# A change to a kernel

A Trainium2 kernel in raw Bass. Each change is traced through the code before it is run; then its result is given, and at the end why.

## The inputs

From the reference program:

~~~python
D_MODEL = 1024
BATCH = 1
SEQ = 512
DEPTH = 2
GRID_W = 64
CTX_LEN = 256
HEAD_DIM = 64
D_MIX = D_MODEL
D_MLSTM = D_MIX // 2
D_NA = D_MIX - D_MLSTM
H_MLSTM = D_MLSTM // HEAD_DIM
H_NA = D_NA // HEAD_DIM
N_GATE = 4 * H_MLSTM
D_IN = 4 * D_MLSTM + 3 * D_NA + N_GATE
MLSTM_CHUNK = 64
NA_ROWS_MAX = 8
NA_COLS = 16
D_FF = 4 * D_MODEL
N_MOD = 6
ROPE_BASE = 10000.0
EPS = 1e-6
F_BIAS_LO = 3.0
F_BIAS_HI = 6.0
N_A_LAYERS = DEPTH // 2
N_B_LAYERS = DEPTH - N_A_LAYERS
LRU_WIDTH = D_MODEL
LRU_BLOCKS = 8
LRU_BLOCK_W = LRU_WIDTH // LRU_BLOCKS
CONV_WIDTH = 4
LRU_C = 8.0
HEAD_DIM_2 = 128
Q_HEADS = D_MODEL // HEAD_DIM_2
KV_HEADS = 2
Q_PER_KV = Q_HEADS // KV_HEADS
DILATION_GROUPS = ((128, 1), (512, 4), (2048, 16))
N_GROUPS = len(DILATION_GROUPS)
ATT_BLOCK = 128
ROPE_DIM = HEAD_DIM_2 // 4
ROPE_THETA = 500000.0
FFN_HIDDEN = -(-8 * D_MODEL // (3 * 256)) * 256
NEG_INF = -1e30
_drawn_inputs = setup_inputs
def setup_inputs(seed=0):
    out = dict(first_inputs(seed))
    for name, value in second_inputs(seed + 1).items():
        if name != "x":
            out[name + "_2"] = value
    return out
def setup_inputs(seed=0):
    import zlib
    import numpy as np
    out = dict(_drawn_inputs(seed))
    spreads = {}
    factors = {'norm1_g': 4.801,
     'mlstm_norm_g': 8.0,
     'rpb': 8.0,
     'norm2_g': 3.442,
     'a_gate_a_b_2': 8.0,
     'a_gate_x_b_2': 8.0,
     'kv_norm_2': 5.385,
     'k_norm_2': 8.0,
     'b_norm_2': 8.0,
     'b_q_norm_2': 8.0,
     'b_ffn_norm_2': 7.402}
    for name, (base, spread) in spreads.items():
        noise = np.random.default_rng([zlib.crc32(name.encode()), seed]).standard_normal(out[name].shape)
        drawn = base * np.exp(spread * noise) if base else spread * noise
        out[name] = jnp.asarray(drawn.astype(out[name].dtype))
    for name, factor in factors.items():
        out[name] = (out[name] * factor).astype(out[name].dtype)
    return out
~~~

## The kernel

This version passes the check below. Parts that the changes do not touch are left out, as marked.

~~~python
from contextlib import ExitStack
from dataclasses import dataclass
import numpy as np
import concourse.bass as bass
from concourse import mybir
F32 = mybir.dt.float32
I32 = mybir.dt.int32
ALU = mybir.AluOpType
ACT = mybir.ActivationFunctionType
AX_X = mybir.AxisListType.X
P = 128
D = 1024
DT = D // P
SEQ, CTX = 512, 256
TOK = CTX + SEQ
CT, XT, TT = CTX // P, SEQ // P, TOK // P
DEPTH = 2
HD = 64
# ... lines 19 to 21 left out
ROWS, COLS, WIN = 8, 64, 16
# ... lines 23 to 34 left out
RING = 3
MOD_RING = 3
MOD_TILES = 48
MOD_FIRST = 16
SLOT = 8 * 256
VEC = {}
def _place_vectors():
    at = 0
# ... lines 43 to 46 left out
        VEC[name] = (at, n)
        at += n
    return at
NVEC = _place_vectors()
CON = {"ident": 0, "perm": 128, "cos": 256, "sin": 768, "colmask": 1280, "sign2": 1408, "invf": 1440, "tri": 1441}
NCON = 1697
# ... lines 53 to 92 left out
class Walk:
    def __init__(self):
        self.slot = self.unit = self.fast = 0
    def arrived(self):
# ... lines 97 to 101 left out
class Own:
# ... lines 103 to 107 left out
    def wait(self):
        if self.n:
            self.eng.wait_ge(self.sem, self.n)
def build(nc, xin, wall, wada, cvec, wgate, wlru, vec, bgate, con, mask2, rpb, pos, out, negd):
    with ExitStack() as ctx:
# ... lines 113 to 118 left out
        X_ = sb("X", DT * TOK)
        H_ = sb("H", DT * TOK)
        ring = sb("ring", RING * SLOT)
        B_ = sb("big", 24832)
        S_ = sb("scratch", 4864)
        con_s = sb("con", NCON)
        ones = sb("ones", 32)
        wx = sb("wx", 2 * TOK)
        vec_s = sb("vec", NVEC)
        bg = sb("bg", DEPTH)
        mods = [sb(f"mod{l}", 48 * 2) for l in range(DEPTH)]
        a1 = [sb(f"a1_{l}", 16) for l in range(DEPTH)]
        a2 = [sb(f"a2_{l}", 16) for l in range(DEPTH)]
        g_sq = sb("g_sq", 16)
        half_b = sb("half_b", 16)
        sums = sb("mod_sums", 48 * 2)
# ... lines 135 to 137 left out
        small = sb("small", 512)
# ... lines 139 to 142 left out
        psum = ctx.enter_context(nc.psum_tensor("psum", [P, 8 * 512], F32))
        X = X_[:].rearrange("p (k t) -> p k t", k=DT)
        H = H_[:].rearrange("p (k t) -> p k t", k=DT)
# ... lines 146 to 153 left out
        def bank(b, n=512, parts=P):
            return psum[0:parts, b * 512:b * 512 + n]
        def v(name, k=0, n=1):
            return vec_s[:, VEC[name][0] + k:VEC[name][0] + k + n]
# ... lines 158 to 167 left out
        VM = region(12288, TT, NH, HD + 1)
        OM = region(15408, TT, 512)
        VN = region(18480, TT, 512)
        HS = region(21552, 4, TT, P)
# ... lines 172 to 188 left out
        ROT = [B_[0:ROPE2, 16384 + 512 * i:16896 + 512 * i] for i in range(3)]
        GB = [B_[:, 20504 + 512 * b:21016 + 512 * b] for b in range(2)]
        HKP = region(18432, DT, SEQ)
        Y2 = region(18432, DIL, D)
        M2 = B_[:, 22528:22528 + NMASK2]
        WB = [a.rearrange("p (i d t) -> p i d t", i=2, d=2) for a in
              (S_[:, 1792:3328], S_[:, 3328:4864], B_[:, 18480:20016], B_[:, 20016:21552])]
        QW = [a.rearrange("p (d t) -> p d t", d=2) for a in (wx[:, 0:768], wx[:, 768:1536], S_[:, 0:768], S_[:, 768:1536])]
        VW = S_[:, 0:1560].rearrange("p (t i w) -> p t i w", t=TT, i=2)
# ... lines 198 to 203 stand in the diff
        cb_sig = S_[:, 0:2 * D]
        wg = S_[:, 3840:4864]
        bias_b = [S_[:, b * 1024:(b + 1) * 1024] for b in range(4)]
        Ssb = [S_[:, 1792 + b * 768:1792 + (b + 1) * 768] for b in range(2)]
        PTs = [S_[:, 3328 + b * 768:3328 + (b + 1) * 768] for b in range(2)]
        T2 = [S_[:, b * 512:(b + 1) * 512] for b in range(4)]
        KSQ = [S_[:, 2816 + b * 512:3328 + b * 512] for b in range(4)] + [S_[:, 0:512], B_[:, 24320:24832]]
        QSQ = [B_[:, 18432 + b * 512:18944 + b * 512] for b in range(8)]
        arrived = [sem(f"slot_arrived{r}") for r in range(RING)]
        half_done = sem("half_done")
        acc_free = [sem(f"acc_free{p}") for p in range(2)]
        consts_in = sem("consts_in")
        x_in = [sem(f"x_in{g}") for g in range(4)]
        bias_in = [sem(f"bias_in{b}") for b in range(4)]
        wg_in = sem("wg_in")
# ... lines 219 to 221 left out
        first_in = [sem(f"first_in{g}") for g in range(4)]
        mod_in = [[sem(f"mod_in{q}_{r}") for r in range((MOD_RING, 4)[q])] for q in range(2)]
        mod_used = sem("mod_used")
        cb_in = sem("cb_in")
        opening_acts = sem("opening_acts")
        sq_done = sem("sq_done")
        sums_made = sem("sums_made")
# ... lines 229 to 233 left out
        rstd_ready = sem("rstd_ready")
        scaled_done = sem("scaled_done")
        h_ready = sem("h_ready")
        gates_mm = sem("gates_mm")
# ... lines 238 to 246 left out
        ones_set = sem("ones_set")
# ... lines 248 to 305 left out
        lam_abs = sem("lam_abs")
# ... lines 307 to 370 left out
        sq_sum = [S_[:, 384 * a:384 * (a + 1)] for a in range(2)]
# ... lines 372 to 376 left out
        CHUNKS = [range(TT), range(CT, TT)]
        LAYER_UNITS, LAYER_SLOTS = 32, 50
        NA_FIRST, KEYS_TURN, STATES, UNITS_FROM = 14, (35, 36, 37), (38, 39, 41, 42), 44
# ... lines 380 to 388 stand in the diff
        def rotated(r):
            return KM[:, r, CTX:TOK] if r < 4 else QM[:, r - 4, CTX:TOK]
        def unit_parts(l, u):
            tl = chunk_group(l, u % 2)
            return u // 2, tl, len(tl) * P, tl[0] * P
# ... lines 394 to 434 left out
            return (2, 5)[f // 2], f % 2
        NA0 = [0, len(na_units(0)), len(na_units(0)) + len(na_units(1))]
        NORMS = [True, True, True] + [False] * 5
# ... lines 438 to 451 stand in the diff
                    h = 2 * p + i
                    sp.dma_start(WB[u % 4][:, i, :, 0:n], negd[0:2, h:h + 1, t0:t0 + n].rearrange("d o t -> o d t")
                                 .to_broadcast([P, 2, n])).then_inc(w_in[u % 4], 16)
            def load_query_weights(l, u):
                p, tl, n, t0 = unit_parts(l, u)
                for i in range(2):
                    h = 2 * p + i
                    sp.dma_start(QW[u % 4][64 * i:64 * i + 64, :, 0:n], negd[2:4, h:h + 1, t0:t0 + n].rearrange("d o t -> o d t")
                                 .to_broadcast([64, 2, n])).then_inc(qw_in[u % 4], 16)
            def recurrence_loads(l, s):
                if s == 5:
                    sp.wait_ge(gate_e, l + 1)
                    for i in range(2):
                        sp.dma_start(negd[2 * i:2 * i + 2].rearrange("d r t -> (d r) t"), rows[i]).then_inc(rows_out, 16)
                elif s == 12:
                    sp.wait_ge(rows_out, 32 * (l + 1))
                    sp.wait_ge(nO, NA0[l + 1])
# ... lines 469 to 474 left out
                elif s == 13:
                    sp.wait_ge(delta_done, 4 * l + 4)
                    load_query_weights(l, 2)
                    load_query_weights(l, 3)
                elif s == 14:
                    for u in range(4, 8):
                        sp.wait_ge(pv_done, 8 * l + u - 3)
# ... lines 482 to 484 left out
            for n in range(N_SLOTS):
                r = n % RING
                if n >= RING:
                    if n - RING in FAST:
                        sp.wait_ge(prod[4], FAST[n - RING] + 1)
# ... lines 490 to 495 stand in the diff
                    for i in range(mod_at, min(mod_at + (4 if n == 21 else 2), MOD_TILES)):
                        if i >= 4:
                            sp.wait_ge(mod_used, MOD_TILES - MOD_FIRST + i - 3)
                        sp.dma_start(mod_ring[1][i % 4], wada[MOD_TILES + i]).then_inc(mod_in[1][i % 4], 16)
                        mod_at = i + 1
            assert mod_at == MOD_TILES
            for p in range(2):
                sp.wait_ge(acc_free[p], N_UNITS // 2)
            sp.wait_ge(c21_done, N_FAST)
            sp.dma_start(out, X[:, :, CTX:TOK]).then_inc(out_done, 16)
            sp.wait_ge(out_done, 16)
        @block.tensor
        def _(pe):
            w = Walk()
            def slot_cols(r, k, c, n):
                at = r * SLOT + k * 256 + c
                return ring[:, at:at + n]
            def wait_slot():
                r, n = w.arrived()
                pe.wait_ge(arrived[r], n)
# ... lines 516 to 523 left out
            def project(rhs_x, rhs_c=None, normed=None, after=None, middle=None):
                r = wait_slot()
                for f in range(2):
                    wait_acc()
                    for k in range(8):
                        if normed is not None and f == 0:
                            pe.wait_ge(h_ready, normed + k + 1)
                        mm = pe.matmul(acc(w.unit), slot_cols(r, k, f * P, P), rhs_x(k), start=k == 0, stop=k == 7)
                        if k == (3 if rhs_c is None else 5) and middle is not None:
                            middle(f)
                    if rhs_c is not None:
                        wait_ctx()
                        for k in range(8):
                            mm = pe.matmul(acc_ctx(w.unit), slot_cols(r, k, f * P, P), rhs_c(k), start=k == 0, stop=k == 7)
                    mm.then_inc(half_done, 1)
                    w.unit += 1
                    if after is not None:
                        after(f)
                w.slot += 1
            def fast_stage(st, y_ready=None, between=lambda x, i: None):
# ... lines 544 to 546 left out
                def product(x, i, b, cols, rhs, start, ready=None):
# ... lines 548 to 550 left out
                    for k in range(kt):
# ... lines 552 to 555 left out
                        mm = pe.matmul(fast_bank(st, q, b), lhsT, rhs(k), start=start and k == 0, stop=k == kt - 1,
                                       skip_group_check=True)
# ... lines 558 to 626 left out
            def project_tokens(lhs, with_ctx, after=None, middle=None):
                r = wait_slot()
                for f in range(2):
# ... lines 630 to 641 left out
                    mm.then_inc(half_done, 1)
                    w.unit += 1
                    if after is not None:
                        after(f)
                w.slot += 1
            def norm(n):
                tl = tiles(NORMS[n])
                def column(t, squares, first):
# ... lines 650 to 661 stand in the diff
                            column(t + 8, sq_sum2[a][:, j * P:(j + 1) * P], False)
                    pe.wait_ge(last_squared, n)
                    for t, a, j in sum_tiles(n):
                        if a == 0:
                            mm = column(t, sq_part[0][:, j * P:(j + 1) * P], False)
                            if n == 4:
                                mm = column(t + 8, sq_part[2][:, j * P:(j + 1) * P], False)
                mm.then_inc(ssq_ready, 1)
                pe.wait_ge(diag_done, n + 1)
                for r in range(2 if n == 4 else 1):
                    for t in tl:
                        b, at = (5, t * P) if t < CT else (4 + r, (t - CT) * P)
                        c = 6 + t + 46 * r
                        mm = pe.matmul(psum[:, b * 512 + at:b * 512 + at + P], small[:, c:c + 1].to_broadcast([P, P]), ident,
                                       start=True, stop=True)
                mm.then_inc(rstd_ready, 1)
            def x_of(buf):
                return lambda k: buf[:, k, CTX:TOK]
            def c_of(buf):
                return lambda k: buf[:, k, 0:CTX]
            def gates(l):
                pe.wait_ge(wg_in, 16 * (l + 1))
                for k in range(8):
                    lhsT = wg[:, k * P:(k + 1) * P]
# ... lines 686 to 691 stand in the diff
                    for t in range(TT):
                        pe.transpose(psum[:, b * 512 + t * 64:b * 512 + (t + 1) * 64], src[:, t * P:(t + 1) * P],
                                     ident[0:64, 0:64])
                for p in range(4):
                    for d in range(2):
                        at, r = 3 * 512 + 384 + (2 * p + d) * TT, 32 * d + 2 * p
                        for i in range(2):
                            mm = pe.matmul(psum[64 * i:64 * i + 64, at:at + TT], ident[0:64, r + i:r + i + 1].to_broadcast([64, 64]),
                                           small[0:64, 108:114], start=True, stop=True, skip_group_check=True)
                mm.then_inc(gates_T, 1)
            def rope(l, r):
# ... lines 703 to 707 left out
                pe.matmul(bank(7), perm, rotated(r), start=True, stop=True).then_inc(rope_mm, 1)
# ... lines 709 to 752 left out
            def unit_scores(l, u):
                p, tl, _, _ = unit_parts(l, u)
# ... lines 755 to 765 left out
            def unit_outputs(l, u):
                p, tl, _, _ = unit_parts(l, u)
# ... lines 768 to 994 left out
            def turn_y(srcs, with_ctx, ready=None):
                for i, src in enumerate(srcs):
# ... lines 997 to 999 left out
                    for t in [*range(CT, TT), *(range(CT) if with_ctx else [])]:
                        if t == 0:
                            wait_ctx()
                        to = acc_ctx(w.unit)[:, t * P:(t + 1) * P] if t < CT else acc(w.unit)[:, (t - CT) * P:(t - CT + 1) * P]
                        mm = pe.transpose(to, src(t), ident)
# ... lines 1005 to 1016 stand in the diff
                        mixer_point(l, 4 * s + 2 * f + 1)
                    if s in (8, 9, 12, 13):
# ... lines 1019 to 1025 stand in the diff
                       lambda i: pe.wait_ge(hs_ready, 2 * l + i // 2 + 1))
                for p in range(2):
                    pe.wait_ge(acc_free[p], w.unit // 2)
                pe.wait_ge(num_read, 8 * l + 8)
                pe.wait_ge(nY, NA0[l + 1])
                fast_stage(Y[l], lambda h, k: None)
                norm(2 * l + 1)
# ... lines 1033 to 1043 left out
            for s in range(8):
                project(xq, normed=32 if s == 0 else None,
                        after=lambda f, s=s: lru_gates(2 * s + f - 1) if 1 <= 2 * s + f <= DT else None)
# ... lines 1047 to 1082 left out
            for s in range(3):
                if s == 1:
                    pe.wait_ge(h_ready, 8 * 8)
                project(xq if s == 0 else lambda k: HKP[:, k, :], normed=48 if s == 0 else None,
                        after=sums_between(0) if s == 2 else None)
# ... lines 1088 to 1112 left out
        def _(act):
# ... lines 1114 to 1116 left out
            def copy_unit(dst, scale, with_ctx, columns):
# ... lines 1118 to 1120 left out
                to, src = dst[:, CTX:TOK], acc(w.unit)
                if columns:
                    to, src = by_column(to), by_row(src)
# ... lines 1124 to 1190 left out
            def std(n):
                act.wait_ge(ssq_ready, n + 1)
                t = 0 if NORMS[n] else CT
                act.activation(small[:, t:TT], psum[:, 3072 + t:3072 + TT], ACT.Sqrt, bias=eps_t[:, 0:1],
                               scale=1.0 / D).then_inc(std_done, 1)
                if n == 4:
                    act.wait_ge(std2_in, 1)
                    act.activation(small[:, 64 + t:64 + TT], small[:, 58 + t:58 + TT], ACT.Sqrt, bias=eps_t[:, 0:1],
                                   scale=1.0 / D).then_inc(std_done, 1)
# ... lines 1200 to 1210 left out
            def na_exps(l, u):
                units, u0 = na_units(l), NA0[l]
                p, q = units[u]
                for i in range(2):
# ... lines 1215 to 1218 left out
                    for t in range(CT if q == "c" else 1):
                        x = SX[u % 2][:, i, t * CTX:(t + 1) * CTX] if q == "c" else SX[u % 2][:, i, :]
                        c = 4 * (u % 2) + 2 * i + t
                        ins = act.activation(x, x, ACT.Exp, bias=small[:, 192 + c:193 + c], scale=-1.0,
# ... lines 1223 to 1230 left out
            def na_out(l, u):
# ... lines 1232 to 1234 left out
                src = psum[:, 3584 + 256 * (u % 2):3840 + 256 * (u % 2)]
# ... lines 1236 to 1240 left out
                for at, n, c in NA_COLUMNS[q]:
                    ins = act.activation(y[:, :, c:c + n // ROWS], by_column(src[:, at:at + n]), ACT.Copy)
# ... lines 1243 to 1247 left out
            def ln_root(l, g):
                n = 4 * len(CHUNKS[l])
                act.wait_ge(ln_var, 2 * l + g + 1)
                act.activation(small[:, 144 + n * g:144 + n * (g + 1)], small[:, 96 + n * g:96 + n * (g + 1)], ACT.Sqrt,
                               bias=eps_t[:, 0:1], scale=1.0 / HD).then_inc(ln_std, 1)
# ... lines 1253 to 1257 left out
            def key_copy(l, r):
# ... lines 1259 to 1261 left out
                if r == 2 and l == 0:
                    act.wait_ge(mod_used, MOD_TILES - MOD_FIRST)
                act.activation(KT[:, 2 * r:2 * r + 2, :], psum[:, 1536:2560].rearrange("p (t c) -> p t c", t=2), ACT.Copy)\
                   .then_inc(kv_copied, 1)
            def unit_exps(l, u):
                p, tl, _, _ = unit_parts(l, u)
                act.wait_ge(w_tri, 8 * l + u + 1)
                for i in range(2):
                    for n, t in enumerate(tl):
                        for d in range(2):
                            x, c = WB[u % 4][:, i, d, n * P:(n + 1) * P], t * 64 + 32 * d + 2 * p + i
                            ins = act.activation(x, x, ACT.Exp, bias=aT[:, c:c + 1])
                    ins.then_inc(w_exp, 1)
            def gate_columns(l):
# ... lines 1276 to 1279 left out
                act.activation(wsT[:], bank(7, TT * 64), ACT.Copy).then_inc(gates_Ts, 1)
            def gate_rows(l):
                act.wait_ge(gates_mm, l + 1)
                for g in range(2):
                    at = slice(64 * g, 64 * g + 64)
                    act.activation(rows[g][:, CTX:TOK], bank(4)[at, :], ACT.Identity, bias=bg[at, l:l + 1])
                    ins = act.activation(rows[g][:, 0:CTX], bank(5, CTX)[at, :], ACT.Identity, bias=bg[at, l:l + 1])
                ins.then_inc(gates_copied, 1)
                act.wait_ge(gate_abs, l + 1)
                act.activation(rows[3], rows[2], ACT.Exp, scale=-1.0).then_inc(gate_exp, 1)
            def gate_exps(l):
# ... lines 1291 to 1293 left out
                act.activation(rows[2], rows[2], ACT.Exp)
                act.activation(small[0:64, 108:114], small[0:64, 108:114], ACT.Exp).then_inc(gate_e, 1)
            def mixer_point(l, pt):
                k, n, u = pt - NA_FIRST, len(na_units(l)), pt - UNITS_FROM + 1
                if pt in (11, 12):
                    value_copy(l, pt - 11, 0)
                    value_copy(l, pt - 11, 1)
                if pt == 12:
# ... lines 1302 to 1307 stand in the diff
                    value_copy(l, (pt - 19) // 2, 0)
                if k % 2 == 0 and 4 <= k <= n + 2:
                    na_out(l, k - 4)
# ... lines 1311 to 1325 left out
            def dilated_attention():
# ... lines 1327 to 1331 left out
                def turned(u):
# ... lines 1333 to 1335 left out
                    act.activation(PTs[u % 2][:, 0:512], bank(4), ACT.Copy).then_inc(aPTs, 1)
# ... lines 1337 to 1346 left out
            def turned_y(n0, n, scale, with_ctx, dst):
                for i in range(n):
                    act.wait_ge(yT_ready, n0 + i + 1)
                    if with_ctx:
                        act.activation(H[:, i, 0:CTX], acc_ctx(w.unit), ACT.Copy, scale=scale(i))
# ... lines 1352 to 1365 stand in the diff
                for p in range(2):
                    if l:
# ... lines 1368 to 1376 stand in the diff
                for s in range(14):
                    for f in range(2):
                        mixer_point(l, 4 * s + 2 * f)
                        if l == 0 and s == 10 and f == 0:
                            act.wait_ge(mod_used, MOD_TILES - MOD_FIRST)
                        if s in (8, 9, 12, 13):
                            def dst(t, n, s=s):
# ... lines 1384 to 1388 left out
                            copy_tokens(f, dst, ACT.Copy if s < 10 else ACT.Tanh, 1.0 if s < 10 else 0.5, ctx_on or s < 10)
                        else:
                            buf, at = ((QN, 0), (KN, 0), (VF, 0), (QN, 2), (KN, 2), (VF, 2), (KM, 0), (KM, 2), None, None,
                                       (QM, 0), (QM, 2))[s]
                            query = s in (0, 3, 10, 11)
# ... lines 1394 to 1400 stand in the diff
                std(2 * l + 1)
                shifts(2 * l + 1, 24)
                fast_stage(MLP[l])
            act.dma_start(LW.rearrange("p k g c -> p (k g c)"), wlru).then_inc(lru_w_in, 16)
            std(4)
            def lru_tile(i):
# ... lines 1407 to 1409 left out
                act.activation(LU[:, i, :], bank(b + 1), ACT.Tanh, bias=half_b[:, 8 + i:9 + i], scale=0.5).then_inc(lru_sig, 1)
# ... lines 1411 to 1415 left out
                act.activation(T2[i % 4], LA[:, i, :], ACT.Tanh, bias=back, scale=back).then_inc(lru_exp, 1)
# ... lines 1417 to 1420 left out
            def gelu_tanh(i):
                act.wait_ge(gelu_in, i + 1)
                act.activation(GB[i % 2], GB[i % 2], ACT.Tanh, scale=GELU_C).then_inc(gelu_sig, 1)
            for u in range(2 * DT):
                half(u % 2)
                src = acc(w.unit)
# ... lines 1427 to 1430 left out
                else:
# ... lines 1432 to 1435 left out
                    act.activation(GB[i % 2], src, ACT.Square, scale=0.044715 ** 0.5).then_inc(acc_free[w.unit % 2], 1)
# ... lines 1437 to 1451 left out
            def head_tile(i, f):
                half(f)
                act.activation(K2[:, i, :], acc(w.unit), ACT.Copy, scale=v("k_norm", i // 2)).then_inc(head_copied, 1)
# ... lines 1455 to 1497 left out
        def _(dve):
# ... lines 1499 to 1505 left out
            def step(ins):
                own(ins)
                own.wait()
            def log_sigmoid(dst, x, e, t, z2, p):
                step(dve.tensor_scalar(t, e, 2.0, None, ALU.add))
                step(dve.reciprocal(t, t))
                step(dve.tensor_tensor(e, e, t, ALU.mult))
                step(dve.tensor_tensor(z2, e, e, ALU.mult))
                step(dve.tensor_scalar(p, z2, 1.0 / 17, None, ALU.mult))
                for odd in (15, 13, 11, 9, 7, 5, 3):
                    step(dve.scalar_tensor_tensor(p, p, 1.0 / odd, z2, ALU.add, ALU.mult))
                step(dve.scalar_tensor_tensor(p, p, 1.0, e, ALU.add, ALU.mult))
                step(dve.tensor_scalar(t, x, 0.0, None, ALU.min))
                step(dve.scalar_tensor_tensor(dst, p, -2.0, t, ALU.mult, ALU.add))
            def mod_tile(w_tile, r, junk):
                if own.n > 1:
                    dve.wait_ge(dve_own, own.n - 1)
                for j, out in ((0, junk), (1, w_tile)):
                    own(dve.scalar_tensor_tensor(out, w_tile, 1.0, cb[:, j * D:(j + 1) * D], ALU.mult,
                                                 ALU.mult, accum_out=sums[:, 2 * r + j:2 * r + j + 1]))
# ... lines 1526 to 1532 left out
            def read_modulation(l, r0, r1):
                own.wait()
                m = mods[l][:].rearrange("p (r j) -> p r j", j=2)
                step(dve.tensor_tensor(m[:, r0:r1, :], sums[:].rearrange("p (r j) -> p r j", j=2)[:, r0:r1, :],
                                       v(f"b_ada{l}", r0, r1 - r0).unsqueeze(2).to_broadcast([P, r1 - r0, 2]), ALU.add))
                for a, row, g in ((a1[l], 8, f"norm1_{l}"), (a2[l], 32, f"norm2_{l}")):
                    if r0 <= row < r1:
                        step(dve.scalar_tensor_tensor(a[:].rearrange("p (r j) -> p r j", j=2), m[:, row:row + 8, :], 1.0,
                                                      v(g, 0, 8).unsqueeze(2).to_broadcast([P, 8, 2]), ALU.add, ALU.mult))
# ... lines 1542 to 1555 left out
            def norm(n, gain):
                if n:
                    inverse(n)
                dve.wait_ge(rstd_ready, n + 1)
                for k in range(DT):
                    if n < 4:
                        a = gain
                        if NORMS[n]:
                            dve.scalar_tensor_tensor(H[:, k, 0:CTX], X[:, k, 0:CTX], a[:, 2 * k + 1:2 * k + 2],
                                                     bank(5, CTX), ALU.mult, ALU.mult)
                        dve.scalar_tensor_tensor(H[:, k, CTX:TOK], X[:, k, CTX:TOK], a[:, 2 * k:2 * k + 1], bank(4),
                                                 ALU.mult, ALU.mult).then_inc(scaled_done, 1)
                    else:
                        g = g_sq[:, 8 + k:9 + k] if n == 4 else v(gain, k)
                        dve.scalar_tensor_tensor(H[:, k, CTX:TOK], X[:, k, CTX:TOK], g, bank(4), ALU.mult, ALU.mult)\
                           .then_inc(h_ready, 1)
                if n == 4:
                    own(dve.tensor_copy(rstd_s[:], bank(5)))
                    dve.wait_ge(h_ready, 40)
# ... lines 1575 to 1973 left out
            def dilated_attention():
                def scores(u):
# ... lines 1976 to 1984 left out
                    for i in (1, 2):
                        a = 344 + (i * 8 + h) * 4 + q
                        c0 = 128 + i * P
                        ins = dve.scalar_tensor_tensor(x[:, c0:c0 + P], psum[:, s + c0:s + c0 + P], small[:, a:a + 1],
# ... lines 1989 to 1991 left out
                    ins.then_inc(aRead, 1)
                    own.wait()
# ... lines 1994 to 1999 left out
                def finish(u):
# ... lines 2001 to 2006 left out
                    dve.tensor_scalar(Y2[:, q, h * P:(h + 1) * P], bank(6 + c, P), r, None, ALU.mult).then_inc(aY, 1)
                for u in range(len(ATTN)):
# ... lines 2009 to 2011 left out
                    if u == 3:
                        query_scales(3, 296, 312)
                    if u == 14:
# ... lines 2015 to 2049 stand in the diff
                    mixer_point(l, pt)
                    if ctx_on and pt == 37:
                        read_modulation(0, MOD_FIRST, MOD_TILES)
                ln_scale(l, 1)
# ... lines 2054 to 2072 left out
            def lru_input(i):
# ... lines 2074 to 2076 left out
                dve.scalar_tensor_tensor(XC[:, i, :], LA[:, i, :], 1.0, T2[i % 4], ALU.add, ALU.mult).then_inc(lru_v, 1)
            def gelu_cube(i):
                dve.wait_ge(acc_free[i % 2], (w.unit + DT + i) // 2 + 1)
                dve.scalar_tensor_tensor(GB[i % 2], GB[i % 2], 1.0, GT[:, i, :], ALU.add, ALU.mult).then_inc(gelu_in, 1)
# ... lines 2081 to 2084 left out
            def gated(i):
                dve.wait_ge(gelu_sig, i + 1)
                dve.scalar_tensor_tensor(GT[:, i, :], GB[i % 2], 1.0, GT[:, i, :], ALU.add, ALU.mult).then_inc(gelu_done, 1)
                dve.wait_ge(gelu_done, i + 1)
                own.wait()
# ... lines 2090 to 2103 left out
                    own(dve.scalar_tensor_tensor(x, x, v("final_g", u - 1), rstd_s[:], ALU.mult, ALU.mult))
# ... lines 2105 to 2113 left out
            for k in range(DT):
                dve.scalar_tensor_tensor(phases(HKP[:, k, :]), by_phase(X[:, k, CTX:TOK]), v("kv_norm", k),
                                         by_phase(bank(4)), ALU.mult, ALU.mult).then_inc(h_ready, 1)
            def rotate(i):
# ... lines 2118 to 2123 left out
                dve.tensor_tensor(x, x, t, ALU.add).then_inc(q_roped, 1)
# ... lines 2125 to 2129 left out
            def scale_key(i):
                dve.wait_ge(k_bc, i + 1)
                dve.wait_ge(q_roped, i + 1)
                dve.tensor_tensor(K2[:, i, :], K2[:, i, :], bank(4 + i % 2), ALU.mult).then_inc(k_normed, 1)
            for i in range(4):
                rotate(i)
            dve.wait_ge(half_done, 2 * (w.slot - w.fast + 4))
# ... lines 2137 to 2161 left out
            fast_stage(YB)
            norm(7, "b_ffn")
            mix_hidden_input(SW1)
            fast_stage(SW1)
# ... lines 2166 to 2172 stand in the diff
                    pool.wait_ge(mod_used, used)
                pool.dma_start(mod_ring[q][i % size], wada[tile]).then_inc(mod_in[q][i % size], 16)
            mixes = 0
            def mix_weights(st, after=lambda x: None):
                nonlocal mixes
                for x, (kind, g, s) in enumerate(st.slots()):
                    q, slot = st.q0 + x, st.slot0 + x
                    r, kt = slot % RING, st.k_half(kind, g)
# ... lines 2181 to 2183 left out
                    pool.wait_ge(arrived[r], 16 * (slot // RING + 1))
# ... lines 2185 to 2188 left out
                    if x == 1 and kind == "in":
                        pool.wait_ge(h_ready, st.h0 + DT)
                    if st.kind == "relu" and kind == "out" and s == 1:
                        pool.wait_ge(hid_mid, st.pairs(g))
                    pool.tensor_tensor(s1, a21, a22, ALU.add).then_inc(combo_own, 1)
                    pool.tensor_tensor(s3, a11, a21, ALU.subtract)
                    pool.wait_ge(combo_own, mixes + 1)
                    pool.tensor_tensor(s2, s1, a11, ALU.subtract).then_inc(combo_own, 1)
                    pool.wait_ge(combo_own, mixes + 2)
# ... lines 2198 to 2206 stand in the diff
                    b = bias_b[h % 4].rearrange("p (c r) -> p c r", r=ROWS)
                    pool.tensor_tensor(b, b, colmask.unsqueeze(2).to_broadcast([P, P, ROWS]), ALU.add)\
                        .then_inc(bias_ready, 1)
                def weigh_values(p):
# ... lines 2211 to 2216 left out
                    for d in range(2):
                        ins = pool.tensor_tensor(VW[:, :, :, 65 * d:65 * d + 65], VM[:, :, 2 * p:2 * p + 2, :],
                                                 ws[:, :, d, 2 * p:2 * p + 2].unsqueeze(3).to_broadcast([P, TT, 2, HD + 1]), ALU.mult)
                    ins.then_inc(vw_ready, 1)
                def add_triangles(u):
                    p, tl, n, t0 = unit_parts(l, u)
                    pool.wait_ge(w_in[u % 4], loaded(l, u))
                    for d in range(2):
                        x = WB[u % 4][:, :, d, 0:n].rearrange("p i (t c) -> p i t c", c=P)
                        ins = pool.tensor_tensor(x, x, tri[d].unsqueeze(1).unsqueeze(1).to_broadcast([P, 2, len(tl), P]), ALU.add)
                    ins.then_inc(w_tri, 1)
# ... lines 2228 to 2288 left out
def _constants():
    con = np.zeros((P, NCON), np.float32)
# ... lines 2291 to 2307 left out
    con[m, 1408] = np.where(first, -1.0, 1.0)
# ... lines 2309 to 2331 left out
    wada = f["w_ada"].reshape(DEPTH, D, MOD_TILES, P).transpose(0, 2, 3, 1).reshape(DEPTH * MOD_TILES, P, D)
    wgate = np.zeros((P, DEPTH, 8, 2, 64), np.float32)
    bgate = np.zeros((2, 64, DEPTH), np.float32)
# ... lines 2335 to 2372 left out
    vec = np.zeros((P, NVEC), np.float32)
    for name, (at, n) in VEC.items():
        vec[:, at:at + n] = vecs[name].reshape(n, P).T
    con, mask2 = _constants()
# ... lines 2377 to 2404 left out
~~~

## The check

Each version is built for the chip and then run in the instruction-level simulator with its race detector on. The run must end, and the outputs must be finite and agree with the reference within bounds. A version can fail by a data race, a semaphore race, a deadlock, NaN or inf, wrong values, a read of memory that it has not written, or a refusal by the build. The simulator fills memory that was never written with NaN and refuses most reads of bytes that still belong to an earlier tile. The race detector takes semaphore waits and drains, with what follows from them, as order. Queue order serves between TensorE's matmuls and transposes, except in the row-tile case below; on another engine it does not order a compute instruction's write after an earlier compute instruction's read, whatever the distance. It also counts as data races, when nothing orders them, two engines on one PSUM bank and 32-partition quadrant, reads included; two matmuls from different row tiles of one tiling mode into one bank and quadrant; and two Pool instructions in which different Q7 cores both read or both write the same 16 partitions, the cores being counted from each operand's start partition. A wait on an engine's compute instruction covers its earlier compute instructions. Most reads of SBUF or PSUM bytes last written under another tensor's name are refused, padding included.

## Change 1, to the kernel above

~~~diff
--- before.py
+++ after.py
@@ -198,6 +198,7 @@
         CS = region(9216, 4, 10, HD + 1)
         wsT = num_b
         first_tiles = [B_[:, t * D:(t + 1) * D] for t in range(MOD_FIRST)]
+        rstd_all = S_[:, 1024:1024 + TOK]
         mod_ring = [[B_[:, r * D:(r + 1) * D] for r in range(MOD_RING)],
                     [B_[:, 18432 + r * D:18432 + (r + 1) * D] for r in range(4)]]
         mod_junk = [B_[:, 15408:16432], B_[:, 23600:24624]]
@@ -380,9 +381,13 @@
         def block_unit(l, slot, f):
             u = LAYER_UNITS * l + 2 * slot + f
             return u % 2, u // 2 + 1
+        FIRST_UNITS = 4
         def acc(u, n=512):
-            return bank(u % 2, n)
+            return bank((0, 1, 3, 7)[u] if u < FIRST_UNITS else u % 2, n)
         def acc_ctx(u):
+            if u < FIRST_UNITS:
+                at = (2, 6)[u // 2] * 512 + u % 2 * CTX
+                return psum[:, at:at + CTX]
             return bank(2, CTX)
         def rotation(pt):
             return {27: 0, 29: 1, 31: 2, 33: 3, 42: 4, 44: 5, 46: 6, 48: 7}.get(pt)
@@ -438,14 +443,18 @@
         @block.sync
         def _(sp):
             sp.dma_start(cb[:], cvec.to_broadcast([P, 2 * D])).then_inc(cb_in, 16)
-            for dst, src in ((con_s[:], con), (vec_s[:], vec), (bg[:], bgate)):
-                sp.dma_start(dst, src).then_inc(consts_in, 16)
+            sp.dma_start(vec_s[:], vec).then_inc(cb_in, 16)
+            sp.dma_start(bg[:], bgate).then_inc(consts_in, 16)
             sp.dma_start(pos_s[0:ROPE2, :], pos.to_broadcast([ROPE2, SEQ])).then_inc(consts_in, 16)
-            sp.wait_ge(first_in[0], 16)
             for g in range(4):
                 at = slice(2 * g * TOK, 2 * (g + 1) * TOK)
                 sp.dma_start(X_[:, at], xin[:, at]).then_inc(x_in[g], 16)
-            sp.wait_ge(first_in[2], 16)
+            def first_modulation(k):
+                sp.dma_start(B_[:, 2 * k * D:2 * (k + 1) * D].rearrange("p (t c) -> p t c", c=D),
+                             wada[k:k + 9:8].rearrange("t p c -> p t c")).then_inc(first_in[k // 2], 16)
+            first_modulation(0)
+            sp.dma_start(con_s[:], con).then_inc(consts_in, 16)
+            first_modulation(1)
             def load_weights(l, u):
                 p, tl, n, t0 = unit_parts(l, u)
                 for i in range(2):
@@ -490,6 +499,9 @@
                     else:
                         sp.wait_ge(half_done, 2 * (n - RING - sum(f < n - RING for f in FAST)) + 2)
                 sp.dma_start(ring[:, r * SLOT:(r + 1) * SLOT], wall[n]).then_inc(arrived[r], 16)
+                if n == 1:
+                    for k in range(2, DT):
+                        first_modulation(k)
                 if n < DEPTH * LAYER_SLOTS:
                     recurrence_loads(n // LAYER_SLOTS, n % LAYER_SLOTS)
                 if 20 < n < 20 + 25:
@@ -650,12 +662,11 @@
                     c = 6 * 512 + t
                     return pe.matmul(psum[:, c:c + 1], squares, ones[:, 0:1], start=first, stop=True, skip_group_check=True)
                 if n == 0:
-                    for k in range(DT):
-                        pe.wait_ge(sq_done, k + 1)
-                        for t in tl:
-                            mm = column(t, H[:, k, t * P:(t + 1) * P], k == 0 and t == tl[0])
+                    pe.wait_ge(sums_made, 1)
+                    for t in tl:
+                        mm = column(t, H[:, 0, t * P:(t + 1) * P], t == tl[0])
                 else:
-                    pe.wait_ge(sums_made, n)
+                    pe.wait_ge(sums_made, n + 1)
                     for i, (t, a, j) in enumerate(sum_tiles(n)):
                         column(t, sq_sum[a][:, j * P:(j + 1) * P], i == 0)
                         if n == 4:
@@ -686,6 +697,25 @@
                     pe.matmul(bank(4), lhsT, H[:, k, CTX:TOK], start=(k == 0), stop=(k == 7))
                     mm = pe.matmul(bank(5, CTX), lhsT, H[:, k, 0:CTX], start=(k == 0), stop=(k == 7))
                 mm.then_inc(gates_mm, 1)
+            def first_units():
+                for n in range(2):
+                    pe.wait_ge(arrived[n], 16)
+                pe.wait_ge(wg_in, 16)
+                for k in range(DT):
+                    pe.wait_ge(h_ready, k + 1)
+                    for u in range(FIRST_UNITS):
+                        lhsT = slot_cols(u // 2, k, u % 2 * P, P)
+                        pe.matmul(acc(u), lhsT, H[:, k, CTX:TOK], start=k == 0, stop=k == 7)
+                        mm = pe.matmul(acc_ctx(u), lhsT, H[:, k, 0:CTX], start=k == 0 and u % 2 == 0, stop=k == 7,
+                                       skip_group_check=True)
+                        if k == 7:
+                            mm.then_inc(half_done, 1)
+                    lhsT = wg[:, k * P:(k + 1) * P]
+                    pe.matmul(bank(4), lhsT, H[:, k, CTX:TOK], start=k == 0, stop=k == 7)
+                    mm = pe.matmul(bank(5, CTX), lhsT, H[:, k, 0:CTX], start=k == 0, stop=k == 7)
+                mm.then_inc(gates_mm, 1)
+                w.slot += 2
+                w.unit += FIRST_UNITS
             def gates_turn(l):
                 pe.wait_ge(gate_e, l + 1)
                 for b, src in ((4, rows[4]), (3, rows[5]), (7, rows[2])):
@@ -1005,12 +1035,14 @@
                     mm.then_inc(yT_ready, 1)
                     w.unit += 1
             pe.wait_ge(ones_set, 1)
-            pe.wait_ge(consts_in, 64)
+            pe.wait_ge(consts_in, 48)
             for l in range(DEPTH):
                 ctx_on = l == 0
                 norm(2 * l)
                 xq, cq = x_of(H), c_of(H)
-                for s in range(14):
+                if l == 0:
+                    first_units()
+                for s in range(0 if l else 2, 14):
                     def middle(f, s=s):
                         mixer_point(l, 4 * s + 2 * f)
                     def after(f, s=s):
@@ -1019,7 +1051,7 @@
                         project_tokens(lambda k, t: H[:, k, t * P:(t + 1) * P], ctx_on or s < 10, after, middle)
                     else:
                         need_c = ctx_on or s not in (0, 3, 10, 11)
-                        project(xq, cq if need_c else None, 16 * l if s == 0 else None, after, middle)
+                        project(xq, cq if need_c else None, 16 if s == 0 else None, after, middle)
                     if s == 0:
                         gates(l)
                 turn_y([lambda t, i=i: HS[:, i, t, :] for i in range(4)], ctx_on,
@@ -1302,6 +1334,9 @@
                     gate_exps(l)
                 if pt == 13:
                     gate_columns(l)
+                    if l:
+                        act.wait_ge(lam_abs, 1)
+                        act.activation(small[:, 464:472], small[:, 448:456], ACT.Exp, scale=-1.0).then_inc(opening_acts, 1)
                     for h in (1, 2, 3):
                         load_bias(l, h)
                 if pt in (23, 25):
@@ -1352,14 +1387,8 @@
                     o, src = dst(i, acc(w.unit))
                     act.activation(o, src, ACT.Copy, scale=scale(i)).then_inc(acc_free[w.unit % 2], 1)
                     w.unit += 1
-            act.wait_ge(cb_in, 16)
-            for g in range(4):
-                act.dma_start(B_[:, g * 4 * D:(g + 1) * 4 * D].rearrange("p (t k) -> p t k", k=D),
-                              wada[4 * g:4 * g + 4].rearrange("t p k -> p t k")).then_inc(first_in[g], 16)
+            act.wait_ge(cb_in, 32)
             act.activation(cb_sig, cb[:], ACT.Sigmoid).then_inc(opening_acts, 1)
-            act.wait_ge(consts_in, 64)
-            act.wait_ge(lam_abs, 1)
-            act.activation(small[:, 464:472], small[:, 448:456], ACT.Exp, scale=-1.0).then_inc(opening_acts, 1)
             act.wait_ge(ones_set, 1)
             for l in range(DEPTH):
                 ctx_on = l == 0
@@ -1368,9 +1397,10 @@
                         act.wait_ge(acc_free[p], w.unit // 2)
                 if l:
                     act.wait_ge(c21_done, w.fast)
-                act.dma_start(wg, wgate[:, l * 1024:(l + 1) * 1024]).then_inc(wg_in, 16)
                 if l == 0:
                     squares()
+                    act.wait_ge(consts_in, 48)
+                act.dma_start(wg, wgate[:, l * 1024:(l + 1) * 1024]).then_inc(wg_in, 16)
                 std(2 * l)
                 shifts(2 * l, 0)
                 load_bias(l, 0)
@@ -1394,7 +1424,7 @@
                             copy_unit(buf[:, at + f, :], HD ** -0.5 if query else 1.0, ctx_on or not query, s < 6)
                         mixer_point(l, 4 * s + 2 * f + 1)
                     w.slot += 1
-                    if s == 0:
+                    if s == (0 if l else 1):
                         gate_rows(l)
                 turned_y(4 * l, 4, lambda i: v(f"mnorm{l}", i), ctx_on, lambda i, s: (H[:, i, CTX:TOK], s))
                 fast_stage(Y[l])
@@ -2015,35 +2045,58 @@
                         query_scales(4, 312, 320)
                 for u in (len(ATTN) - 2, len(ATTN) - 1):
                     finish(u)
+            def recurrence_decay():
+                lam = v("lam", 0, 8)
+                dve.scalar_tensor_tensor(small[:, 448:456], lam, -1.0, lam, ALU.mult, ALU.max).then_inc(lam_abs, 1)
+                dve.wait_ge(opening_acts, 2)
+                log_sigmoid(small[:, 440:448], lam, small[:, 464:472], small[:, 472:480], small[:, 480:488], small[:, 488:496])
+                step(dve.tensor_scalar(small[:, 440:448], small[:, 440:448], 4.0, None, ALU.mult))
+                for b, name in ((0, "ga_b"), (8, "gx_b")):
+                    step(dve.tensor_scalar(half_b[:, b:b + 8], v(name, 0, 8), 0.5, None, ALU.mult))
+                step(dve.tensor_scalar(small[:, 456:464], small[:, 440:448], -1.0, None, ALU.mult))
+                step(dve.tensor_tensor(g_sq[:, 0:8], v("final_g", 0, 8), v("final_g", 0, 8), ALU.mult))
+                step(dve.tensor_tensor(g_sq[:, 8:16], v("final_g", 0, 8), v("a_norm", 0, 8), ALU.mult))
             step(dve.memset(eps_t[:], EPS))
             dve.memset(ones[:], 1.0).then_inc(ones_set, 1)
-            dve.wait_ge(consts_in, 64)
-            lam = v("lam", 0, 8)
-            dve.scalar_tensor_tensor(small[:, 448:456], lam, -1.0, lam, ALU.mult, ALU.max).then_inc(lam_abs, 1)
-            dve.wait_ge(opening_acts, 2)
-            log_sigmoid(small[:, 440:448], lam, small[:, 464:472], small[:, 472:480], small[:, 480:488], small[:, 488:496])
-            step(dve.tensor_scalar(small[:, 440:448], small[:, 440:448], 4.0, None, ALU.mult))
-            for b, name in ((0, "ga_b"), (8, "gx_b")):
-                step(dve.tensor_scalar(half_b[:, b:b + 8], v(name, 0, 8), 0.5, None, ALU.mult))
-            step(dve.tensor_scalar(small[:, 456:464], small[:, 440:448], -1.0, None, ALU.mult))
-            dve.wait_ge(ones_set, 1)
-            step(dve.tensor_tensor(g_sq[:, 0:8], v("final_g", 0, 8), v("final_g", 0, 8), ALU.mult))
-            step(dve.tensor_tensor(g_sq[:, 8:16], v("final_g", 0, 8), v("a_norm", 0, 8), ALU.mult))
             dve.wait_ge(opening_acts, 1)
             step(dve.tensor_tensor(cb[:], cb[:], cb_sig, ALU.mult))
-            for t in range(MOD_FIRST):
-                if t % 4 == 0:
-                    dve.wait_ge(first_in[t // 4], 16)
-                if t == 12:
+            for k in range(1, DT):
+                dve.wait_ge(sq_done, k + 1)
+                ins = dve.tensor_tensor(H[:, 0, :], H[:, 0, :], H[:, k, :], ALU.add)
+                if k < DT - 1:
+                    step(ins)
+            ins.then_inc(sums_made, 1)
+            def first_feature(k):
+                if k % 2 == 0:
+                    dve.wait_ge(first_in[k // 2], 32)
+                mod_tile(first_tiles[2 * k + 1], DT + k, mod_junk[1])
+                mod_tile(first_tiles[2 * k], k, mod_junk[1])
+                if k == 0:
+                    dve.wait_ge(consts_in, 48)
                     inverse(0)
-                mod_tile(first_tiles[t], t, psum[:, 0:D])
-            read_modulation(0, 0, MOD_FIRST)
+                    dve.wait_ge(rstd_ready, 1)
+                    own(dve.tensor_copy(rstd_all, psum[:, 2048:2048 + TOK]))
+                own.wait()
+                m, a = (x.rearrange("p (r j) -> p r j", j=2) for x in (mods[0][:], a1[0][:]))
+                bias = vec_s[:, VEC["b_ada0"][0] + k:VEC["b_ada0"][0] + k + 9:8].unsqueeze(2).to_broadcast([P, 2, 2])
+                step(dve.tensor_tensor(m[:, k:k + 9:8, :], sums[:].rearrange("p (r j) -> p r j", j=2)[:, k:k + 9:8, :], bias, ALU.add))
+                step(dve.scalar_tensor_tensor(a[:, k:k + 1, :], m[:, DT + k:DT + k + 1, :], 1.0,
+                                              v("norm1_0", k).unsqueeze(2).to_broadcast([P, 1, 2]), ALU.add, ALU.mult))
+                dve.scalar_tensor_tensor(H[:, k, 0:CTX], X[:, k, 0:CTX], a1[0][:, 2 * k + 1:2 * k + 2], rstd_all[:, SEQ:TOK],
+                                         ALU.mult, ALU.mult)
+                dve.scalar_tensor_tensor(H[:, k, CTX:TOK], X[:, k, CTX:TOK], a1[0][:, 2 * k:2 * k + 1], rstd_all[:, 0:SEQ],
+                                         ALU.mult, ALU.mult).then_inc(scaled_done, 1)
+            for k in range(DT):
+                first_feature(k)
             for l in range(DEPTH):
                 ctx_on = l == 0
-                norm(2 * l, a1[l])
                 if ctx_on:
                     ring_tiles(0, 0, 6, mod_junk[0])
+                else:
+                    norm(2 * l, a1[l])
                 gates(l)
+                if l:
+                    recurrence_decay()
                 if ctx_on:
                     ring_tiles(0, 6, 4, mod_junk[0])
                 for pt in range(NA_FIRST, 56):
@@ -2166,7 +2219,7 @@
             assert (w.slot, w.unit, w.fast) == (N_SLOTS, N_UNITS, N_FAST), (w.slot, w.unit, w.fast)
         @block.gpsimd
         def _(pool):
-            pool.wait_ge(consts_in, 64)
+            pool.wait_ge(consts_in, 48)
             def load_mod(q, i, tile, used):
                 size = len(mod_ring[q])
                 if used > 0:
@@ -2198,9 +2251,7 @@
                     pool.tensor_tensor(s4, a12, s2, ALU.subtract).then_inc(combos_ready, 1)
                     mixes += 2
                     after(x)
-            for g in range(4):
-                pool.wait_ge(first_in[g], 16)
-            pool.wait_ge(scaled_done, 1)
+            pool.wait_ge(scaled_done, 6)
             for l in range(DEPTH):
                 def add_mask(h):
                     pool.wait_ge(bias_in[h % 4], 16 * (l * NH // 4 + h // 4 + 1))
~~~

### Trace

1. The hunks, in order.
- `rstd_all = S_[:, 1024:1792]`, new, inside `cb_sig = S_[:, 0:2048]`.
- `acc`/`acc_ctx`: units 0..3 go to banks 0, 1, 3, 7; their context halves to banks 2 and 6.
- SP opening: `vec` moves to `cb_in` (total 32), `consts_in` totals 48; `first_modulation(k)` loads `wada[k]`, `wada[k+8]` into `B_[:, 2kD:2(k+1)D]` on `first_in[k // 2]`.
- SP slot loop: `first_modulation(2..7)` after slot 1.
- PE `norm`: n == 0 reads `H[:, 0]` after `sums_made` 1; later waits become `n + 1`.
- PE `first_units`: banks 0 to 7, `half_done`, `gates_mm`.
- PE main loop: `consts_in` 48, layer 0 starts at s = 2, `normed` 16.
- ACT `mixer_point`: the `lam` Exp moves to layer 1, pt 13.
- ACT opening: modulation loads removed, waits removed.
- ACT: `wg` load moves behind `squares()` and `consts_in` 48; `gate_rows(0)` moves to s == 1.
- DVE: `recurrence_decay`, sum of squares, `first_feature`.
- Pool: `consts_in` 48; `first_in` waits go, `scaled_done` 1 becomes 6.

2. DMA counts. `cb_in`: two DMAs, 32, waited at 32 by ACT. `consts_in`: `bg`, `pos_s`, `con_s`, 48, waited at 48 everywhere printed. `first_in[g]`: k = 2g and 2g+1, 32, waited at 32 for even k. Every wait is the full total, so no partial sum meets it. Do readers of `vec_s` still have order? DVE waits `opening_acts` 1, incremented after ACT's `cb_in` 32. Pool waits `scaled_done` 6, which follows from that.

3. Tile mapping. `wada[k:k+9:8]` gives tiles k and k+8; `first_tiles[2k]` is row k, `first_tiles[2k+1]` is row 8+k. `mod_tile(first_tiles[2k+1], DT + k)` and `mod_tile(first_tiles[2k], k)` agree. For k = 7: `wada[7:16:8]` is 7 and 15, into `B_[:, 14336:16384]`. The junk target `mod_junk[1]` at 23600:24624 lies clear of 0:16384. Its two writers are separated by `dve.wait_ge(dve_own, own.n - 1)`, which covers the previous j = 0 instruction. `m[:, k:k+9:8]` and the bias slice pick rows k and 8+k; `a` uses row 8+k, as `read_modulation` does with `row` 8.

4. Sum of squares. `H[:, 0] += H[:, k]` after `sq_done` k+1; k = 1 waits for 2, covering squares 0 and 1 on ACT. `step` orders k = 1..6; k = 7 increments `sums_made` to 1, hence `n + 1` later. Does `first_feature` overwrite `H[:, 0]` while PE reads it? The write follows `dve.wait_ge(rstd_ready, 1)`, after PE's `column` matmuls. `H[:, k]` rewritten after its own read: the `own.wait()` on a later DVE instruction covers it.

5. `rstd_all`. ACT writes `cb_sig`, DVE reads it under `step`, then DVE writes 1024:1792; same tensor `S_`, ordered. PSUM 2048:2816 is bank 4 (512 x tokens) then bank 5's first 256 (context), matching `rstd_all[:, 0:SEQ]` and `[:, SEQ:TOK]`. The old `norm(0)` read the same banks. Do PE's gate matmuls into banks 4 and 5 collide with the copy? `own.wait()` precedes the scaling, then `scaled_done`, `shifts`, `h_ready` 1: ordered. Is `rstd_all` overwritten while read? `bias_b[1]` (1024:2048) is loaded at pt 13, after all eight `shifts`. `load_bias(l, 0)` follows `shifts(0, 0)` and targets 0:1024. `bias_b[3]` overlaps `wg`, also loaded at pt 13, after `gate_rows` has waited `gates_mm`.

6. PSUM groups in `first_units`. Banks 0, 1, 3, 7, 4, 5 each hold one group with `start` at k = 0. Bank 2 holds u = 0 in columns 0:256 and u = 1 in 256:512; only u = 0 starts. The Trainium skill, "PSUM — Partial Sum Buffer", allows this: one `first_mm` clears the bits of the whole bank, and a later group on disjoint columns overwrites first. Bank 6 works alike for u = 2, 3. Bank 6 earlier held the sums read by `std(0)` on ACT; `h_ready` 1 comes from `shifts`, issued on ACT after `std`, which covers it (the increment in `shifts` is left out; `normed` counts imply it).

7. `half_done` at k = 7. Increments go 1, 2, 3, 4 after u = 0..3. ACT's `copy_unit` for unit 0 reads bank 0 and `acc_ctx(0)`, bank 2 columns 0:256, all four quadrants. PE's order at k = 7 is: acc(0), acc_ctx(0) with increment 1, acc(1), then `acc_ctx(1)` into bank 2 columns 256:512 with increment 2. If ACT starts unit 0 at `half_done` 1, its read of bank 2 is unordered with that PE write, and the check counts two engines on one bank and quadrant as a race. What does ACT wait for? The wait lines of `copy_unit` (1118 to 1120) and `half` are left out. The printed counts constrain it: `project` increments once for each f, ACT's `half(f)` takes the half as argument, and DVE counts `2 * (w.slot - w.fast + 4)` per slot. So f = 0 corresponds to 2·slot + 1, which is 1 for unit 0. No hunk alters these waits. In the old code `acc_ctx` was one region with `wait_ctx()` before each write; `first_units` calls no such wait and `acc_ctx(1)` waits only on `h_ready` 8.

8. Could another wait close it? Between `shifts` and the unit-0 copy ACT runs `load_bias(0, 0)` and `mixer_point(0, 0)`. The printed branches need pt 11 or more, or k ≥ 4. `gate_rows`, which waits `gates_mm` 1 and would cover every matmul of `first_units`, now comes after s == 1, later than all four copies. No printed line orders ACT's bank-2 read after increment 2. The same holds for unit 2: read at count 3, bank 6 written by `acc_ctx(3)` at count 4. The `with_ctx` argument is `ctx_on or not query`, true in layer 0, so the context read takes place.

9. Unit 4 onward. Unit 4 writes bank 0 after `wait_acc()`, with `acc_free[0]` 2 by parity counting, covering copies 0 and 2. Its context write into bank 2 follows `wait_ctx()`, whose body is left out; the same wait for `acc_free[0]` 2 also covers ACT's read of unit 1 in bank 2, since copy 1 comes before copy 2 on ACT. PE skips `mixer_point` 0..7 in layer 0 and `gates(0)`; `gates_mm` is still incremented once.

10. Deadlock? SP issues slots 0, 1, then the modulation tiles, before its first wait at n = 3 (`half_done` 2). ACT: sigmoid, squares, `wg`, `std(0)`. DVE: sums, `mod_tile`, `inverse(0)`. PE: `norm(0)`, then `wg_in`. No cycle. In layer 1, DVE increments `lam_abs` after `gates(1)` and waits `opening_acts` 2, given by ACT at pt 13 after `gate_columns`; ACT's path there needs `gates(1)` work already issued, and DVE's mixer points start at 14. The body of `gates` is left out.

11. Pool's `scaled_done` 6. Features 0..5 cover `B_[:, 0:12288]`; `mod_ring[0]` is 0:3072, consumed by feature 1. Tiles 12..15 at 12288:16384 overlap `VM` and `mod_junk[0]`; DVE's `ring_tiles` writes that junk after feature 7's `own.wait()`. Pool's opening writes are left out; a write there to `VM` would be a second possible race.

12. Weighing. Counts, mapping and accumulation flags hold. The bank-2 conflict of steps 7 and 8 is an ordering gap independent of timing, met at the first unit copy of layer 0, and ranks first; it rests on the per-half count implied by the printed lines. The gaps of steps 9 and 11 are possible only, and also data races. The forecast is a PSUM bank race.

Verdict before the run: it fails with a data race (chance of passing: 24 in 100).

### Result

The version failed with a data race.

~~~text
PsumBankConflict: PSUM bank conflict (core 0): Activation READ(psum) and the earlier PE WRITE(psum) both use PSUM bank 2, partitions 0-31, and nothing orders them: the earlier instruction is PE instruction #86 and engine Activation is only synchronized with PE instructions through #84.
Prior Instruction I-753 :  PE Matmult out=[dt.float32@psum_set+1280:[[4096, 128], [1, 256]]] in=[dt.float32@H_set+5376:[[6144, 128], [1, 256]], dt.float32@ring_set+1920:[[6144, 128], [1, 128]]] start_tensor_calc=False stop_tensor_calc=True tile_size=(128, 128) tile_position=(0, 0)  update:S[half_done]++1
Current Instruction I-11377 : ACT Activation wait:S[half_done]>=1 out=[dt.float32@big_set+6144:[[24832, 128], [1, 256]]] in=[dt.float32@psum_set+1024:[[4096, 128], [1, 256]], 0, 0.125, 0] func=ActivationFunctionType.Copy 
~~~

## Trying a fix

Step 7 found this: I-11377 waits `half_done` 1 and reads bank 2 (`psum_set+1024`), while PE instruction #86, I-753, writes unit 1's context at `psum_set+1280`; Activation covers PE only through #84. Units 2 and 3 repeat it in bank 6. Both contexts must precede either increment.

~~~diff
--- before.py
+++ after.py
@@ -704,11 +704,13 @@
                 for k in range(DT):
                     pe.wait_ge(h_ready, k + 1)
-                    for u in range(FIRST_UNITS):
-                        lhsT = slot_cols(u // 2, k, u % 2 * P, P)
-                        pe.matmul(acc(u), lhsT, H[:, k, CTX:TOK], start=k == 0, stop=k == 7)
-                        mm = pe.matmul(acc_ctx(u), lhsT, H[:, k, 0:CTX], start=k == 0 and u % 2 == 0, stop=k == 7,
-                                       skip_group_check=True)
-                        if k == 7:
-                            mm.then_inc(half_done, 1)
+                    for s in range(FIRST_UNITS // 2):
+                        pair = [(u, slot_cols(s, k, u % 2 * P, P)) for u in (2 * s, 2 * s + 1)]
+                        for u, lhsT in pair:
+                            pe.matmul(acc_ctx(u), lhsT, H[:, k, 0:CTX], start=k == 0 and u % 2 == 0, stop=k == 7,
+                                      skip_group_check=True)
+                        for u, lhsT in pair:
+                            mm = pe.matmul(acc(u), lhsT, H[:, k, CTX:TOK], start=k == 0, stop=k == 7)
+                            if k == 7:
+                                mm.then_inc(half_done, 1)
                     lhsT = wg[:, k * P:(k + 1) * P]
                     pe.matmul(bank(4), lhsT, H[:, k, CTX:TOK], start=k == 0, stop=k == 7)
~~~

At k = 7 both context products of a pair now precede its first `half_done` increment, so counts 1 and 3 cover banks 2 and 6. The four increments keep their order and still follow each unit's last product, so the slot waits hold; the even unit still starts its shared bank first. A later fault may have been hidden: `wait_ctx()` before unit 4, Pool's opening writes, or `small` columns in layer 1. Those are left out, but a pass is likelier. Chance of passing: 77 in 100.

The patched version passed the check.

The pass confirms that both context products of a pair now precede the first count that releases a reader, in bank 2 and in its twin, bank 6. The patch cures the fault; the patched version was not run on a chip. The try's "must" is too strict: a PE wait for unit 0's read before unit 1's last context write would also order the two. The check found no later fault behind the first. The count 3 for unit 2's reader rests on the left-out wait in `copy_unit`; the message prints only the count 1 of unit 0's.

## Why change 1 failed

The rule is the check's: two engines on one PSUM bank and 32-partition quadrant need an order between them, even on disjoint columns. The Trainium skill, "PSUM — Partial Sum Buffer", agrees.

Before the change, `project` called `wait_ctx()` before each context write, which likely held unit 1's write until unit 0's context had been read (its body is left out); `first_units` calls no such wait.

A chip would be harmed where the two accesses overlap: the skill reports a collision error and wrong read data.

The trace in hindsight. Steps 7 and 8 decided it, with the real cause. The wait in `copy_unit` was left out and was inferred from counts; the message confirms it.

Steps 9, 10 and 11 rested in part on left-out bodies. The patched version keeps unit 4's `wait_ctx()` and Pool's `scaled_done` 6 unchanged, so the doubts of steps 9 and 11 are no faults for the check, and step 10's finding of no cycle holds, since that run ended.

To carry over. When two accumulation groups share a PSUM bank and quadrant, check that the increment releasing the first reader sits on the last matmul into them, or on a later TensorE compute instruction or drain, not merely after the last one into the reader's columns, or that each later matmul there waits for that read.
